# A change to a kernel

A Trainium2 kernel in raw Bass. Each change is traced through the code before it is run; then its result is given, and at the end why.

## The inputs

From the reference program:

~~~python
D_MODEL = 1024
BATCH = 1
SEQ = 2048
DEPTH = 1
DEC_BATCH = 8
DEC_SEQ = 4
PAST_LEN = 4096
PAGE_SIZE = 128
HEAD_DIM = 64
D_ATT = D_MODEL // 2
N_HEADS = D_ATT // HEAD_DIM
N_KV_HEADS = 2
IDX_HEADS = 4
IDX_DIM = 64
TOPK_MAX = 256
Q_BLOCK = 128
N_BUCKETS = 32
MAX_DISTANCE = 128
D_SSD = D_MODEL - D_ATT
SSD_HEAD_DIM = 64
SSD_HEADS = D_SSD // SSD_HEAD_DIM
SSD_GROUPS = 2
D_STATE = 64
CONV_W = 4
CONV_DIM = D_SSD + 2 * SSD_GROUPS * D_STATE
SSD_CHUNK = 128
N_EXPERT_GROUPS = 4
EXPERTS_PER_GROUP = 8
N_EXPERTS = N_EXPERT_GROUPS * EXPERTS_PER_GROUP
TOP_K_INNER = 2
D_EXPERT = D_MODEL // 2
ROW_BLOCK = 128
EPS = 1e-6
SPLIT_SIZES = (D_ATT, N_KV_HEADS * HEAD_DIM, N_KV_HEADS * HEAD_DIM, IDX_HEADS * IDX_DIM, IDX_DIM, IDX_HEADS, D_SSD, CONV_DIM, SSD_HEADS)
IN_DIM = D_ATT + 4 * N_KV_HEADS * HEAD_DIM // 2 + IDX_HEADS * IDX_DIM + IDX_DIM + IDX_HEADS + D_SSD + CONV_DIM + SSD_HEADS
kernel_name = 'hymba_dsa_ssd_hier_moe_step'
~~~

The reference program's inputs, by name, type and shape:

~~~text
x_prompt: float32 [1, 2048, 1024]
x_sample: float32 [8, 4, 1024]
cache_k: float32 [1, 320, 128, 2, 64]
cache_v: float32 [1, 320, 128, 2, 64]
cache_kidx: float32 [1, 320, 128, 64]
state_conv: float32 [1, 8, 3, 768]
state_ssm: float32 [1, 8, 8, 64, 64]
page_table: int32 [8, 32]
rel_bias: float32 [32, 8]
norm1_w: float32 [1, 1024]
w_in: float32 [1, 1024, 2380]
conv_w: float32 [1, 4, 768]
conv_b: float32 [1, 768]
dt_bias: float32 [1, 8]
a_log: float32 [1, 8]
d_skip: float32 [1, 8]
ssd_norm_w: float32 [1, 512]
w_out: float32 [1, 1024, 1024]
norm2_w: float32 [1, 1024]
w_router_group: float32 [1, 1024, 4]
b_router_group: float32 [1, 4]
w_router_expert: float32 [1, 1024, 32]
b_router_expert: float32 [1, 32]
w_gate: float32 [1, 32, 1024, 512]
w_up: float32 [1, 32, 1024, 512]
w_down: float32 [1, 32, 512, 1024]
norm_f_w: float32 [1024]
~~~

## The kernel

This version passes the check below. Parts that the changes do not touch are left out, as marked.

~~~python
from contextlib import ExitStack
import numpy as np
import concourse.bass as bass
from concourse import mybir
F32 = mybir.dt.float32
I32 = mybir.dt.int32
U32 = mybir.dt.uint32
BF16 = mybir.dt.bfloat16
ALU = mybir.AluOpType
ACT = mybir.ActivationFunctionType
AX = mybir.AxisListType
ds = bass.ds
# ... lines 13 to 15 left out
SEQ = 2048
# ... lines 17 to 32 left out
NEXP = 32
# ... lines 34 to 50 left out
MASKN = GW * (NG - 1)
# ... lines 52 to 110 left out
def picks():
# ... lines 112 to 122 left out
    p["row_of"] = (r[:, None] // 32 == c[None, :] // 32) & (r[:, None] % DEC_T == c[None, :] % DEC_T)
# ... lines 124 to 134 left out
class Alloc:
# ... lines 136 to 148 left out
    def sem(self, name):
        sem = self.nc.alloc_semaphore(name=f"{self.stage}_{name}")
        self.sems.append(sem)
        return sem
# ... lines 153 to 161 left out
SEARCH = ("sc", "U", "bits_i", "ub", "xb", "cand", "took", "lo16", "hi16", "cnt", "lim", "need", "low", "zero")
def search_state(a):
# ... lines 164 to 166 left out
    t.update({n: a.sb(n, [P, GROUP]) for n in ("cnt", "lim", "need", "low")})
    return t
def project(nc, io, keep):
    with Alloc(nc, "pj") as a:
# ... lines 171 to 192 left out
        sc, U, bits_i, ub, xb, cand, took, lo16, hi16, cnt, lim, need, low, zero = (keep["se"][n] for n in SEARCH)
        rb, rb31 = a.sb("rb", [BUCKETS, HEADS]), a.sb("rb31", [BUCKETS, HEADS])
        rl = U[:, 0:IDXH * 512].rearrange("p (h n) -> p h n", h=IDXH)
        hits = [U[:, n * (MASKN // 2):(n + 1) * (MASKN // 2)].bitcast(BF16) for n in range(GROUP)]
# ... lines 197 to 212 left out
        sc_ok, cand_ok, acnt_ok, mask_ok, mask_st = (a.sem(n) for n in ("sc_ok", "cand_ok", "acnt_ok", "mask_ok", "mask_st"))
# ... lines 214 to 231 left out
        def keys(h, s):
            return GW * h + P * (s + 1)
        def row_of(h, s):
            at = sum(keys(h, j) for j in range(s))
            return sc[:, at:at + keys(h, s)]
# ... lines 237 to 245 left out
        def _(sp):
# ... lines 247 to 264 left out
            def store_masks(h):
                for s in range(GROUP):
                    sp.wait_ge(mask_ok, GROUP * h + s + 1)
                    sp.dma_start(io["mask"][GROUP * h + s][:, 0:keys(h, s)], row_of(h, s)).then_inc(mask_st, 16)
# ... lines 269 to 359 left out
        def _(v):
            v.memset(ssq[:], 0.0).then_inc(normed, 1)
            v.memset(cnt[:], 0.0)
# ... lines 363 to 404 left out
            def index_scores(h, s):
                row = row_of(h, s)
# ... lines 407 to 413 left out
                        v.tensor_scalar(dst[:, P * s:wd], keep["before"], LOW, None, ALU.mult)
# ... lines 415 to 422 left out
            def count(h, tiles, op):
                for s in tiles:
                    v.tensor_scalar(hits[s][:, 0:keys(h, s)], row_of(h, s), cand[:, s:s + 1].bitcast(F32), None, op, ALU.add, accum_out=cnt[:, s:s + 1])
            def sign(h):
# ... lines 427 to 432 left out
                count(h, both, ALU.is_ge)
                for s in by_vector(h):
                    v.memset(lim[:, s:s + 1], float(keys(h, s) - TOPK))
                for s in by_scalar(h):
                    v.memset(lim[:, s:s + 1], float(keys(h, s) - 2 * TOPK))
                v.drain()
                v.tensor_scalar(xb[:], cnt[:], float(TOPK), -1.0, ALU.is_lt, ALU.mult)
                v.drain()
            def steps(h, k0, k1):
                for k in range(k0, k1):
                    v.scalar_tensor_tensor(cand[:], ub[:], bits_i[:, k:k + 1], xb[:], ALU.bitwise_or, ALU.bitwise_xor)
                    v.drain().then_inc(cand_ok, 1)
                    count(h, by_vector(h), ALU.is_lt)
                    v.drain()
                    v.wait_ge(acnt_ok, BITS * h + k + 1)
                    v.tensor_tensor(took[:], cnt[:], lim[:], ALU.is_le)
# ... lines 449 to 452 left out
            def masks(h):
# ... lines 454 to 457 left out
                count(h, by_scalar(h), ALU.is_gt)
                v.drain()
                v.tensor_scalar(took[:, mine], cnt[:, mine], float(TOPK), None, ALU.is_ge)
# ... lines 461 to 478 left out
                count(h, range(GROUP), ALU.is_gt)
                v.tensor_scalar(low[:], cand[:].bitcast(F32), 0.5 * LOW, None, ALU.max)
                v.drain()
                v.tensor_scalar(need[:], cnt[:], -1.0, float(TOPK), ALU.mult, ALU.add)
                v.drain()
                for s in range(GROUP):
                    n = keys(h, s)
                    drop_mask(v, row_of(h, s), cand[:, s:s + 1].bitcast(F32), need[:, s:s + 1], low[:, s:s + 1],
# ... lines 487 to 557 left out
        def _(act_e):
# ... lines 559 to 561 left out
            def squares(g, parts, subs):
                for s in range(subs):
                    act_e.drain()
                    act_e.wait_ge(x_in[s], 16 * g + 16)
                    act_e.activation(junk[0:parts, :], x[0:parts, s, :], ACT.Square, accum_out=ssq[0:parts, s:s + 1]).then_inc(sq, 1)
            def evac(g, m):
# ... lines 568 to 577 left out
                elif m == 4:
                    dst = keep["kT"][:, t0:t0 + GW]
                elif m < 7:
                    dst = qis[:, m - 5, :]
                elif m == 7:
# ... lines 583 to 606 left out
            def steps(h, k0, k1):
                for k in range(k0, k1):
                    act_e.wait_ge(cand_ok, BITS * h + k + 1)
                    for s in by_scalar(h):
                        act_e.activation(hits[s][:, 0:keys(h, s)], row_of(h, s), ACT.Sign, bias=cand[:, s:s + 1].bitcast(F32),
                                         scale=-1.0, accum_out=cnt[:, s:s + 1])
# ... lines 613 to 772 left out
def ssd_prompt(nc, io, keep):
    with Alloc(nc, "sp") as a:
# ... lines 775 to 777 left out
        after = a.sb("after", [P, P])
# ... lines 779 to 810 left out
        S = a.sb("S", [P, H2, HD])
# ... lines 812 to 899 left out
        def _(s):
# ... lines 901 to 922 left out
            def squares(c, b):
                for g in range(2):
# ... lines 925 to 927 left out
                    s.activation(junk[:], y[:, b, 4 * g:4 * g + 4, :], ACT.Square, accum_out=ssq[:, g:g + 1]).then_inc(sq_ok, 1)
# ... lines 929 to 1119 left out
def ssd_sample(nc, io, keep):
    with Alloc(nc, "sd") as a:
# ... lines 1122 to 1127 left out
        S = a.sb("S", [P, B8, 256])
# ... lines 1129 to 1132 left out
        sc, U, bits_i, ub, xb, cand, took, lo16, hi16, cnt, lim, need, low, zero = (keep["se"][n] for n in SEARCH)
        hits = [U[:, n * (MASKN // 2):(n + 1) * (MASKN // 2)].bitcast(BF16) for n in range(GROUP)]
# ... lines 1135 to 1146 left out
        par_in, prep_v, smalls, sums, rows_ok, seg_ok, s_turned, s_copied, exps, segexp, scaled, w_ok, yo_ok, yd_ok, st_ok, s_new, y_raw, sq_ok, ms_ok, pow_ok, y_ok, o_turned, o_copied, pick_in, pt_in, idx_ok, cand_ok, acnt_ok, y_half = (
            a.sem(n) for n in ("par_in", "prep_v", "smalls", "sums", "rows_ok", "seg_ok", "s_turned", "s_copied", "exps", "segexp",
                               "scaled", "w_ok", "yo_ok", "yd_ok", "st_ok", "s_new", "y_raw", "sq_ok", "ms_ok", "pow_ok", "y_ok", "o_turned",
                               "o_copied", "pick_in", "pt_in", "idx_ok", "cand_ok", "acnt_ok", "y_half"))
        block = a.block()
        def row_of(i):
            at = sum(search_keys(n) for n in range(i))
            return sc[:, at:at + search_keys(i)]
# ... lines 1155 to 1181 left out
        def _(s):
            def step(k):
                s.wait_ge(cand_ok, k + 1)
                for i in range(MINE, GROUP):
                    s.activation(hits[i][:, 0:search_keys(i)], row_of(i), ACT.Sign, bias=cand[:, i:i + 1].bitcast(F32), scale=-1.0, accum_out=cnt[:, i:i + 1])
# ... lines 1187 to 1201 left out
            step(0)
            for k in range(1, FIRST_STEPS):
                step(k)
            s.wait_ge(y_raw, 1)
            for g in range(2):
                s.drain()
                s.activation(junk[:], y[:, 4 * g:4 * g + 4, :], ACT.Square, accum_out=ssq[:, g:g + 1]).then_inc(sq_ok, 1)
# ... lines 1209 to 1212 left out
        def _(v):
            def begin(k):
                v.scalar_tensor_tensor(cand[:], ub[:], bits_i[:, LATE + k:LATE + k + 1], xb[:], ALU.bitwise_or, ALU.bitwise_xor)
                v.drain().then_inc(cand_ok, 1)
                for i in range(MINE):
                    v.tensor_scalar(hits[i][:, 0:search_keys(i)], row_of(i), cand[:, i:i + 1].bitcast(F32), None, ALU.is_lt, ALU.add, accum_out=cnt[:, i:i + 1])
                v.drain()
            def end(k):
                v.wait_ge(acnt_ok, k + 1)
                v.tensor_tensor(took[:], cnt[:], lim[:], ALU.is_le)
# ... lines 1223 to 1337 left out
def score_sample(nc, io, keep):
    with Alloc(nc, "ss") as a:
# ... lines 1340 to 1349 left out
        sc, U, bits_i, ub, xb, cand, took, lo16, hi16, cnt, lim, need, low, zero = (keep["se"][n] for n in SEARCH)
        hits = [U[:, n * (MASKN // 2):(n + 1) * (MASKN // 2)].bitcast(BF16) for n in range(GROUP)]
# ... lines 1352 to 1358 left out
        names = ("w_ok", "wp_ok", "wr_ok", "q_ok", "t_ok", "t_cp", "s_ok", "tail_ok", "r_ok", "tr_ok", "shw_ok", "sum_ok", "x_ok", "st", "cand_ok", "acnt_ok", "mask_ok", "mask_st")
        sm = {n: a.sem(n) for n in names}
        block = a.block()
        keys = search_keys
        def row_of(i):
            at = sum(keys(n) for n in range(i))
            return sc[:, at:at + keys(i)]
        iview = io["cache_kidx"].rearrange("l n (r k) d -> (l n r) (k d)", k=ROWK)
        @block.sync
        def _(sp):
            for n in range(2, 4):
                store_states(sp, io, keep, n)
            for i in range(GROUP):
                sp.wait_ge(sm["mask_ok"], i + 1)
                sp.dma_start(io["mask"][GROUP * G2 + i][:, 0:keys(i)], row_of(i)).then_inc(sm["mask_st"], 16)
# ... lines 1374 to 1381 left out
        def _(s):
            def steps(k0, k1):
                for k in range(k0, k1):
                    s.wait_ge(sm["cand_ok"], k + 1 - K0)
                    for i in range(MINE, GROUP):
                        s.activation(hits[i][:, 0:keys(i)], row_of(i), ACT.Sign, bias=cand[:, i:i + 1].bitcast(F32), scale=-1.0, accum_out=cnt[:, i:i + 1])
# ... lines 1388 to 1407 left out
        def _(v):
# ... lines 1409 to 1431 left out
            def count(tiles, op):
                for i in tiles:
                    v.tensor_scalar(hits[i][:, 0:keys(i)], row_of(i), cand[:, i:i + 1].bitcast(F32), None, op, ALU.add, accum_out=cnt[:, i:i + 1])
            def steps(k0, k1):
                for k in range(k0, k1):
                    v.scalar_tensor_tensor(cand[:], ub[:], bits_i[:, LATE + k:LATE + k + 1], xb[:], ALU.bitwise_or, ALU.bitwise_xor)
                    v.drain().then_inc(sm["cand_ok"], 1)
                    count(range(MINE), ALU.is_lt)
                    v.drain()
                    v.wait_ge(sm["acnt_ok"], k + 1 - K0)
                    v.tensor_tensor(took[:], cnt[:], lim[:], ALU.is_le)
# ... lines 1443 to 1445 left out
            def threshold():
# ... lines 1447 to 1449 left out
                count(range(MINE, GROUP), ALU.is_gt)
                v.drain()
                v.tensor_scalar(took[:, mine], cnt[:, mine], float(TOPK), None, ALU.is_ge)
# ... lines 1453 to 1468 left out
                count(range(GROUP), ALU.is_gt)
                v.tensor_scalar(low[:], cand[:].bitcast(F32), 0.5 * LOW, None, ALU.max)
                v.drain()
                v.tensor_scalar(need[:], cnt[:], -1.0, float(TOPK), ALU.mult, ALU.add)
                v.drain()
            def mask(i):
                n = keys(i)
                drop_mask(v, row_of(i), cand[:, i:i + 1].bitcast(F32), need[:, i:i + 1], low[:, i:i + 1],
# ... lines 1477 to 1521 left out
                        pe.matmul(M[:, 64:64 + T], shift(c), swt[:, c, :], start=(c == 0), stop=(c == B - 1))
                pe.wait_ge(sm["r_ok"], b + 1)
                for n in range(2):
                    mm = pe.matmul(X[:, n, :], shw[:, b, :], sw[:, b % 2, 512 * n:512 * n + 512], start=(b == 0), stop=(b == B - 1))
                if b + 1 < B:
                    mm.then_inc(sm["st"], 1)
                else:
                    mm.then_inc(sm["sum_ok"], 1)
def search_sign(v, count, cnt, ub, xb, cand):
    v.drain()
    v.memset(cand[:], 0)
    v.memset(ub[:], 0)
    v.drain()
    count(cand, ALU.is_ge)
    v.drain()
    v.tensor_scalar(xb[:], cnt[:], float(TOPK), -1.0, ALU.is_lt, ALU.mult)
    v.drain()
def search_bit(v, k, count, cnt, ub, xb, cand, took, bits_i, bits_f):
    v.scalar_tensor_tensor(cand[:], ub[:], bits_i[0:ub.shape[0], ds(k, 1)], xb[:], ALU.bitwise_or, ALU.bitwise_xor)
    v.drain()
    count(cand, ALU.is_ge)
    v.drain()
    v.tensor_scalar(took[:], cnt[:], float(TOPK), bits_f[0:ub.shape[0], ds(k, 1)], ALU.is_ge, ALU.mult)
    v.drain()
    v.tensor_tensor(ub[:], ub[:], took[:], ALU.bitwise_or)
    v.drain()
def search_end(v, ub, xb, cand):
    v.tensor_tensor(cand[:], ub[:], xb[:], ALU.bitwise_xor)
    v.drain()
def search_threshold(v, count, cnt, ub, xb, cand, took, bits_i, bits_f):
    search_sign(v, count, cnt, ub, xb, cand)
    with v.Fori(0, BITS) as k:
        search_bit(v, k, count, cnt, ub, xb, cand, took, bits_i, bits_f)
    search_end(v, ub, xb, cand)
def drop_mask(v, x, thr, need, low, eq, cum, zero):
    v.tensor_scalar(eq, x, thr, None, ALU.is_equal)
    v.drain()
    v.tensor_tensor_scan(cum, eq, zero, 0.0, ALU.add, ALU.add)
    v.drain()
    v.scalar_tensor_tensor(eq, cum, need, eq, ALU.is_gt, ALU.mult)
    v.drain()
    v.scalar_tensor_tensor(x, x, low, eq, ALU.is_lt, ALU.add)
    v.drain()
    v.tensor_scalar(x, x, NEG, None, ALU.mult)
    return v.drain()
def attend_prompt(nc, io, keep):
    with Alloc(nc, "ap") as a:
        PAIRS = 4
        bias = a.sb("bias", [P, HEADS, 2 * P])
        bits_i = a.sb("bits_i", [P, 2 * (BITS + 1)], I32)
        H = NG - 1
        sc = a.sb("sc", [P, sum(GW * H + P * (s + 1) for s in range(GROUP))])
        mk = a.sb("mk", [P, 2, MASKN])
        rl = a.sb("rl", [P, IDXH, 512])
        qs = a.sb("qs", [P, 2, 4, P])
        qi = a.sb("qi", [P, GROUP, 2, P])
        L = a.sb("L", [P, 2, 2, SEQ])
        PT = a.sb("PT", [P, 2, SEQ])
        zero = a.sb("zero", [P, 1])
        last = a.sb("last", [P, 2, 2, 512])
        m2 = a.sb("m2", [P, HEADS, SEQ // 512])
        nm = a.sb("nm", [P, HEADS])
        rs = a.sb("rs", [P, 2, HEADS])
        rr = a.sb("rr", [P, 2, HEADS])
        ost = a.sb("ost", [P, 2, 512])
        R = a.sb("R", [P, 512])
        ub, xb, cand, took = (a.sb(n, [P, GROUP], I32) for n in ("ub", "xb", "cand", "took"))
        lo16, hi16 = a.sb("lo16", [P, SHARE], I32), a.sb("hi16", [P, SHARE], I32)
        cnt, lim, need, low = (a.sb(n, [P, GROUP]) for n in ("cnt", "lim", "need", "low"))
        marks = a.sb("marks", [P, 2, SEQ])
        hits = [marks[:, n // 2, SEQ // 2 * (n % 2):SEQ // 2 * (n % 2) + SEQ // 2].bitcast(BF16) for n in range(GROUP)]
        SB = a.ps("SB", [P, 4, 512])
        TB = [a.ps(f"TB{n}") for n in range(2)]
        OB = a.ps("OB")
        CB = a.ps("CB")
        part, dcand, dtook = a.sb("part", [P, 1]), a.sb("dcand", [P, 1], I32), a.sb("dtook", [P, 1], I32)
        dub, dxb = keep["ub"], keep["xb"]
        par_in, relu_ok, sc_ok, near_ok, masked = (a.sem(n) for n in ("par_in", "relu_ok", "sc_ok", "near_ok", "masked"))
        mk_in = [a.sem(f"mk_in{i}") for i in range(2)]
        bias_in = [a.sem(f"bias_in{c}") for c in range(PAIRS)]
# ... lines 1602 to 1607 stand in the diff
        scaled = a.sem("scaled")
        att_st = [a.sem(f"att_st{i}") for i in range(2)]
        block = a.block()
        def keys(s):
            return GW * H + P * (s + 1)
        def row_of(s):
            at = sum(keys(j) for j in range(s))
            return sc[:, at:at + keys(s)]
        def mask_of(i):
            return mk[:, TILE.index(i) % 2, 0:P * (i + 1)] if i < GROUP * H else row_of(i - GROUP * H)
        def pieces(i):
            n = P * (i + 1)
            first = n % 512 or 512
            return [(0, first)] + [(o, 512) for o in range(first, n, 512)]
        def blocks(i):
            n = P * (i + 1)
            return [(o, min(512, n - o)) for o in range(0, n, 512)]
        def index_block(n):
            s, kc = n // NG, n % NG
            return s, kc, (GW if kc < H else P * (s + 1))
        TILE = tuple(range(8)) + tuple(range(8, TILES))
        piece0 = [PAIRS * sum(len(pieces(i)) for i in TILE[0:j]) for j in range(TILES + 1)]
        block0 = [2 * PAIRS * sum(len(blocks(i)) for i in TILE[0:j]) for j in range(TILES + 1)]
        order = [(j, c) for j in range(TILES) for c in range(PAIRS)]
        FIRST = GROUP * PAIRS
        def use_piece(j, c, p):
            q = piece0[j] + len(pieces(TILE[j])) * c + p
            u = PAIRS * j + c
            return q + 2 * min(u + 1, FIRST)
        def use_half(n, half):
            j, c = order[n]
            return piece0[j] + len(pieces(TILE[j])) * c + 2 * n + half
        def before(use):
            for n in range(FIRST):
                for half in range(2):
                    if use_half(n, half) == use:
                        return relu_ok, IDXH * n + 2 * half + 2
            for j, c in order:
                for p in range(len(pieces(TILE[j]))):
                    if use_piece(j, c, p) == use:
                        return ttr_ok, 2 * (piece0[j] + len(pieces(TILE[j])) * c + p + 1)
        BEGIN = FIRST - 1
        STEP0 = [0] * (BEGIN + 1)
        for u in range(BEGIN, len(order)):
            STEP0.append(min(STEP0[-1] + (2 if BEGIN + 2 <= u < BEGIN + 4 else 1), BITS))
        CUT = STEP0.index(BITS)
        SAMPLED = 36
        SUM0 = [0] * (SAMPLED + 1)
        for u in range(SAMPLED, len(order)):
            SUM0.append(SUM0[-1] + (2 if u >= len(order) - PAIRS else 1))
        assert SUM0[-1] == BITS + 1
        def search_steps(u):
            return range(STEP0[u], STEP0[u + 1])
        @block.sync
        def _(sp):
            def queries(j):
                i = TILE[j]
                if j >= 2:
                    sp.wait_ge(ttr_ok, 2 * piece0[j - 1])
                sp.dma_start(qs[:, j % 2], io["qT"][:, :, i * P:(i + 1) * P].rearrange("c p t -> p c t")).then_inc(q_in[j % 2], 16)
            def mask(j):
                i = TILE[j]
                if j >= 2:
                    sp.wait_ge(ttr_ok, 2 * piece0[j - 1])
                sp.dma_start(mk[:, j % 2, 0:P * (i + 1)], io["mask"][i][:, 0:P * (i + 1)]).then_inc(mk_in[j % 2], 16)
            def index_queries(s):
                i = GROUP * H + s
                sp.dma_start(qi[:, s], io["qiT"][:, :, i * P:(i + 1) * P].rearrange("c p t -> p c t")).then_inc(qi_in[s], 16)
            index_queries(0)
            queries(0)
            mask(0)
            for c in range(PAIRS):
                for h in (c, c + PAIRS):
                    sp.dma_start(bias[:, h, :], io["skew"][h, 0:P * 383].rearrange("(q c) -> q c", c=383)[:, 127:383]).then_inc(bias_in[c], 16)
            sp.dma_start(bits_i[:], io["bitrow"]).then_inc(par_in, 16)
            for s in range(1, GROUP):
                index_queries(s)
            for j in range(1, TILES):
                queries(j)
                if TILE[j] < GROUP * H:
                    mask(j)
        @block.gpsimd
        def _(pool):
            def nearest(u):
                j, c = order[u]
                i = TILE[j]
                o, w = pieces(i)[-1]
                near = min(w, 2 * P)
                if c == 0:
                    if i < GROUP * H:
                        pool.wait_ge(mk_in[j % 2], 16 * (j // 2 + 1))
                    else:
                        pool.wait_ge(masked, i - GROUP * H + 1)
                if u < PAIRS:
                    pool.wait_ge(bias_in[c], 32)
                if u >= 2:
                    j2, c2 = order[u - 2]
                    pool.wait_ge(ttr_ok, 2 * (piece0[j2] + len(pieces(TILE[j2])) * (c2 + 1)))
                for e in range(2):
                    if w > near:
# ... lines 1708 to 1713 stand in the diff
            def inverse_in(j):
                pool.wait_ge(rr_st, 16 * (j + 1))
                if j:
                    pool.wait_ge(scaled, j)
                both = io["rrT"][j].rearrange("(g c) q -> g (c q)", g=KVH)
                for g in range(KVH):
                    pool.dma_start(R[HD * g:HD * g + HD, :], both[g:g + 1, :].to_broadcast([HD, 512])).then_inc(r_in, 16)
            def scale(j):
                i = TILE[j]
                pool.wait_ge(r_in, 32 * (j + 1))
                pool.wait_ge(ost_ok, j + 1)
                pool.tensor_tensor(ost[:, j % 2, :], ost[:, j % 2, :], R[:], ALU.mult).then_inc(scaled, 1)
                pool.wait_ge(scaled, j + 1)
                pool.dma_start(io["attT"][:, :, i * P:(i + 1) * P].rearrange("c p t -> p c t"),
                               ost[:, j % 2, :].rearrange("p (c t) -> p c t", c=PAIRS)).then_inc(att_st[j % 2], 16)
# ... lines 1729 to 1734 stand in the diff
                    inverse_in(j - 1)
                if j and c == 3:
# ... lines 1737 to 1742 stand in the diff
            pool.wait_ge(att_st[0], 16 * TILES // 2)
            pool.wait_ge(att_st[1], 16 * TILES // 2)
        @block.scalar
        def _(s_):
            def positive(n):
                w = index_block(n)[2]
                for h in range(IDXH):
                    u = use_half(n, h // 2)
                    s_.wait_ge(s_ok, 2 * u + h % 2 + 1)
                    if n:
                        s_.wait_ge(sc_ok, IDXH * (n - 1) + h + 1)
                    s_.activation(rl[:, h, 0:w], SB[:, 2 * (u % 2) + h % 2, 0:w], ACT.Relu).then_inc(relu_ok, 1)
            def count(i):
                s_.activation(hits[i][:, 0:keys(i)], row_of(i), ACT.Sign, bias=cand[:, i:i + 1].bitcast(F32),
                              scale=-1.0, accum_out=cnt[:, i:i + 1])
            def output(j):
                s_.wait_ge(pv_ok, 2 * PAIRS * (j + 1))
                if j >= 2:
                    s_.wait_ge(att_st[j % 2], 16 * (j // 2))
                s_.activation(ost[:, j % 2, :], OB[:], ACT.Copy).then_inc(ost_ok, 1)
            def turned(u, e):
                j, c = order[u]
                for k, (o, w) in enumerate(blocks(TILE[j])):
                    t = block0[j] + (2 * c + e) * len(blocks(TILE[j])) + k
                    s_.wait_ge(tp_ok, t + 1)
                    if e == 0 and k == 0 and u:
                        s_.wait_ge(pv_ok, 2 * u)
                    s_.activation(PT[:, e, o:o + w], TB[t % 2][:, 0:w], ACT.Copy).then_inc(pt_ok, 1)
            positive(0)
            for u, (j, c) in enumerate(order):
                n = P * (TILE[j] + 1)
                for e in range(2):
                    s_.wait_ge(nm_ok, 2 * u + e + 1)
                    if c == 0 and e == 0 and j >= 2:
                        s_.wait_ge(rr_ok, j - 1)
                    h = c + PAIRS * e
                    s_.activation(L[:, u % 2, e, 0:n], L[:, u % 2, e, 0:n], ACT.Exp, bias=nm[:, h:h + 1],
                                  accum_out=rs[:, j % 2, h:h + 1]).then_inc(exp_ok, 1)
                if c == 0 and j:
                    output(j - 1)
                if u + 1 < FIRST:
                    positive(u + 1)
                for step in search_steps(u)[1:]:
                    s_.wait_ge(cand_ok, step + 1)
                    count(2)
                    count(3)
                    s_.drain().then_inc(acnt_ok, 1)
                turned(u, 0)
                ahead = search_steps(u + 1)[0:1] if u + 1 < len(order) else []
                for step in ahead:
                    s_.wait_ge(cand_ok, step + 1)
                    count(2)
                turned(u, 1)
                for step in ahead:
                    count(3)
                    s_.drain().then_inc(acnt_ok, 1)
            output(TILES - 1)
        @block.vector
        def _(v):
            v.memset(zero[:], 0.0)
            v.memset(dcand[:], 0)
            v.memset(dub[:], 0)
            v.memset(cand[:], 0)
            v.memset(ub[:], 0)
            for s in range(GROUP):
                v.memset(lim[:, s:s + 1], float(keys(s) - (TOPK if s < MINE else 2 * TOPK)))
            def index_scores(n):
                s, kc, w = index_block(n)
                dst = row_of(s)[:, GW * kc:GW * kc + w]
                if kc == H:
                    if s:
                        v.memset(dst[:, 0:P * s], 0.0)
                    v.tensor_scalar(dst[:, P * s:w], keep["before"], LOW, None, ALU.mult)
                for h in range(IDXH):
                    weight = keep["widx"][:, GROUP * H + s, h:h + 1]
                    v.drain()
                    v.wait_ge(relu_ok, IDXH * n + h + 1)
                    if kc < H and h == 0:
                        v.tensor_scalar(dst, rl[:, h, 0:w], weight, None, ALU.mult).then_inc(sc_ok, 1)
                    else:
                        v.scalar_tensor_tensor(dst, rl[:, h, 0:w], weight, dst, ALU.mult, ALU.add).then_inc(sc_ok, 1)
                v.drain()
            def count(tiles, op):
                for s in tiles:
                    v.tensor_scalar(hits[s][:, 0:keys(s)], row_of(s), cand[:, s:s + 1].bitcast(F32), None, op, ALU.add, accum_out=cnt[:, s:s + 1])
            def sign():
                v.wait_ge(par_in, 16)
                v.drain()
                v.tensor_scalar(xb[:], cnt[:], float(TOPK), -1.0, ALU.is_lt, ALU.mult)
                v.drain()
# ... lines 1833 to 1839 stand in the diff
                v.drain()
                v.scalar_tensor_tensor(ub[:], took[:], bits_i[:, BITS + 1 + step:BITS + 2 + step], ub[:], ALU.logical_shift_left, ALU.bitwise_or)
                v.drain()
            def threshold():
                mine = slice(MINE, GROUP)
                v.tensor_tensor(cand[:], ub[:], xb[:], ALU.bitwise_xor)
                v.drain()
                count(range(MINE, GROUP), ALU.is_gt)
                v.drain()
                v.tensor_scalar(took[:, mine], cnt[:, mine], float(TOPK), None, ALU.is_ge)
                v.tensor_scalar(lo16[:], ub[:, mine], 0xFFFF, None, ALU.bitwise_and)
                v.tensor_scalar(hi16[:], ub[:, mine], 16, None, ALU.logical_shift_right)
                v.drain()
                v.tensor_tensor(lo16[:], lo16[:], took[:, mine], ALU.add)
                v.drain()
                v.tensor_scalar(took[:, mine], lo16[:], 16, None, ALU.logical_shift_right)
                v.tensor_scalar(lo16[:], lo16[:], 0xFFFF, None, ALU.bitwise_and)
                v.drain()
                v.tensor_tensor(hi16[:], hi16[:], took[:, mine], ALU.add)
                v.drain()
                v.tensor_scalar(hi16[:], hi16[:], 16, None, ALU.logical_shift_left)
                v.drain()
                v.tensor_tensor(ub[:, mine], hi16[:], lo16[:], ALU.bitwise_or)
                v.drain()
                v.tensor_tensor(cand[:, mine], ub[:, mine], xb[:, mine], ALU.bitwise_xor)
                v.drain()
                count(range(GROUP), ALU.is_gt)
                v.tensor_scalar(low[:], cand[:].bitcast(F32), 0.5 * LOW, None, ALU.max)
                v.drain()
                v.tensor_scalar(need[:], cnt[:], -1.0, float(TOPK), ALU.mult, ALU.add)
                v.drain()
            def mask_part(s, part):
                x, n = row_of(s), keys(s)
                eq, cum = marks[:, 0, 0:n], marks[:, 1, 0:n]
                if part == 0:
                    v.tensor_scalar(eq, x, cand[:, s:s + 1].bitcast(F32), None, ALU.is_equal)
                    v.drain()
                    v.tensor_tensor_scan(cum, eq, bc(zero[:], [P, n]), 0.0, ALU.add, ALU.add)
                elif part == 1:
                    v.scalar_tensor_tensor(eq, cum, need[:, s:s + 1], eq, ALU.is_gt, ALU.mult)
                elif part == 2:
                    v.scalar_tensor_tensor(x, x, low[:, s:s + 1], eq, ALU.is_lt, ALU.add)
                else:
                    v.tensor_scalar(x, x, NEG, None, ALU.mult).then_inc(masked, 1)
                v.drain()
            def count_sampled():
                v.tensor_scalar(rl[:].rearrange("p h n -> p (h n)")[:, 0:SEG], keep["xs"][:], dcand[:].bitcast(F32), None, ALU.is_ge, ALU.add, accum_out=part[:]).then_inc(part_ok, 1)
            def sign_sampled():
                v.wait_ge(sum_ok, 1)
                v.tensor_scalar(dxb[:], CB[:, 0:1], float(TOPK), -1.0, ALU.is_lt, ALU.mult)
                v.drain()
            def candidate_sampled(step):
                v.scalar_tensor_tensor(dcand[:], dub[:], bits_i[:, step:step + 1], dxb[:], ALU.bitwise_or, ALU.bitwise_xor)
                v.drain()
                count_sampled()
            def settle_sampled(step):
                v.wait_ge(sum_ok, step + 2)
                v.tensor_scalar(dtook[:], CB[:, 0:1], float(TOPK), keep["bit_f"][:, step:step + 1], ALU.is_ge, ALU.mult)
                v.drain()
                v.tensor_tensor(dub[:], dub[:], dtook[:], ALU.bitwise_or)
                v.drain()
            def inverse(j):
                v.wait_ge(exp_ok, 2 * PAIRS * (j + 1))
                if j >= 2:
                    v.wait_ge(rr_st, 16 * (j - 1))
                v.reciprocal(rr[:, j % 2, :], rs[:, j % 2, :]).then_inc(rr_ok, 1)
            def sampled(n):
                if n == 0:
                    count_sampled()
                elif n == 1:
                    sign_sampled()
                    candidate_sampled(0)
                else:
                    settle_sampled(n - 2)
                    candidate_sampled(n - 1)
            def pair(j, c):
                u, i = PAIRS * j + c, TILE[j]
                mask = mask_of(i)
                if c == 0 and i < GROUP * H:
                    v.wait_ge(mk_in[j % 2], 16 * (j // 2 + 1))
                todo = pieces(i)
                for p, (o, w) in enumerate(todo):
                    use = use_piece(j, c, p)
                    for e in range(2):
                        h = c + PAIRS * e
                        added = mask[:, o:o + w]
                        if p + 1 == len(todo):
                            v.wait_ge(near_ok, 2 * u + e + 1)
                            added = last[:, u % 2, e, 0:w]
                        v.wait_ge(s_ok, 2 * use + e + 1)
                        v.tensor_tensor_reduce(L[:, u % 2, e, o:o + w], SB[:, 2 * (use % 2) + e, 0:w],
                                               added, 1.0, -3.0e38, ALU.add, ALU.max,
                                               m2[:, h, p:p + 1]).then_inc(ttr_ok, 1)
                        v.drain()
# ... lines 1934 to 1943 stand in the diff
            for u, (j, c) in enumerate(order):
                if SUM0[u + 1] > SUM0[u]:
                    sampled(SUM0[u])
                pair(j, c)
                if u + 1 < FIRST:
                    index_scores(u + 1)
                    if u % PAIRS == PAIRS - 2:
                        count((u // PAIRS,), ALU.is_ge)
# ... lines 1952 to 1958 stand in the diff
                        candidate(step + 1)
                if u + 1 == BEGIN:
                    sign()
                    candidate(0)
                if c == 0 and j:
                    inverse(j - 1)
                if u == CUT:
                    threshold()
                if CUT < u <= GROUP * H * PAIRS - 1:
                    for part_ in range(4):
                        if part_ * (GROUP * H * PAIRS - 1 - CUT) // 4 == u - CUT - 1:
                            mask_part(0, part_)
                if GROUP * H <= j < TILES - 1:
                    mask_part(j + 1 - GROUP * H, c)
            settle_sampled(BITS - 1)
            inverse(TILES - 1)
        @block.tensor
        def _(pe):
            ident = keep["ident"]
            def free(use):
                if use >= 2:
                    pe.wait_ge(*before(use - 2))
            def index_half(n, half):
                s, kc, w = index_block(n)
                use = use_half(n, half)
                if kc == 0 and half == 0:
                    pe.wait_ge(qi_in[s], 16)
                free(use)
                for h in (2 * half, 2 * half + 1):
                    hs = slice(HD * (h % 2), HD * (h % 2) + HD)
                    pe.matmul(SB[:, 2 * (use % 2) + h % 2, 0:w], qi[hs, s, h // 2, :], keep["kiT"][hs, GW * kc:GW * kc + w],
                              start=True, stop=True).then_inc(s_ok, 1)
            def scores(j, c, p):
                use = use_piece(j, c, p)
                if c == 0 and p == 0:
                    pe.wait_ge(q_in[j % 2], 16 * (j // 2 + 1))
                free(use)
                o, w = pieces(TILE[j])[p]
                for e in range(2):
                    hs = slice(HD * e, HD * e + HD)
                    pe.matmul(SB[:, 2 * (use % 2) + e, 0:w], qs[hs, j % 2, c, :], keep["kT"][hs, o:o + w], start=True, stop=True).then_inc(s_ok, 1)
            def turn(j, c, e, k):
                u = PAIRS * j + c
                every = blocks(TILE[j])
                o, w = every[k]
                t = block0[j] + (2 * c + e) * len(every) + k
                if k == 0:
                    pe.wait_ge(exp_ok, 2 * u + e + 1)
                if t >= 2:
                    pe.wait_ge(pt_ok, t - 1)
                for at in range(0, w, P):
                    mm = pe.transpose(TB[t % 2][:, at:at + P], L[:, u % 2, e, o + at:o + at + P], ident)
                mm.then_inc(tp_ok, 1)
            def values(j, c):
                i = TILE[j]
                if c == 0 and j:
                    pe.wait_ge(ost_ok, j)
                for kb in range(i + 1):
                    if kb % 4 == 0:
                        pe.wait_ge(pt_ok, block0[j] + (2 * c + 1) * len(blocks(i)) + kb // 4 + 1)
                    for e in range(2):
                        mm = pe.matmul(OB[HD * e:HD * e + HD, P * c:P * c + P], keep["V"][:, kb, HD * e:HD * e + HD],
                                       PT[:, e, P * kb:P * kb + P], start=(kb == 0), stop=(kb == i))
                        if kb == i:
                            mm.then_inc(pv_ok, 1)
            def sum_sampled(n):
                pe.wait_ge(part_ok, n)
                pe.matmul(CB[:, 0:1], keep["same_row"], part[:], start=True, stop=True).then_inc(sum_ok, 1)
            index_half(0, 0)
            index_half(0, 1)
            for p in range(len(pieces(TILE[0]))):
                scores(0, 0, p)
            for u, (j, c) in enumerate(order):
                ahead = [(order[u + 1], p) for p in range(len(pieces(TILE[order[u + 1][0]])))] if u + 1 < len(order) else []
                turns = [(e, k) for e in range(2) for k in range(len(blocks(TILE[j])))]
                if u + 1 < FIRST:
                    index_half(u + 1, 0)
                    index_half(u + 1, 1)
                for (j2, c2), p in ahead[0:2]:
                    scores(j2, c2, p)
# ... lines 2039 to 2053 left out
def attend_sample(nc, io, keep):
    with Alloc(nc, "as") as a:
# ... lines 2056 to 2078 left out
        cand = a.sb("cand", [P, 1], I32)
# ... lines 2080 to 2131 left out
        def _(s):
# ... lines 2133 to 2136 left out
            for b in range(B):
# ... lines 2138 to 2145 left out
                s.activation(L[:, 0:PSEG], SB[:].rearrange("p b n -> p (b n)"), ACT.Exp, bias=nm[:], accum_out=rs2[:, 0:1])
                s.activation(L[:, PSEG:SEG], M[:, 0:T], ACT.Exp, bias=nm[:], accum_out=rs2[:, 1:2])
# ... lines 2148 to 2157 left out
        def _(v):
# ... lines 2159 to 2162 left out
            v.tensor_scalar(cum[:], x[:], cand[:].bitcast(F32), None, ALU.is_gt, ALU.add, accum_out=part[:]).then_inc(sm["cnt_ok"], 1)
# ... lines 2164 to 2167 left out
            v.tensor_scalar(eq[:], x[:], cand[:].bitcast(F32), None, ALU.is_equal, ALU.add, accum_out=part[:]).then_inc(sm["cnt_ok"], 1)
# ... lines 2169 to 2175 left out
            v.scalar_tensor_tensor(x[:], x[:], low[:], eq[:], ALU.is_lt, ALU.add)
# ... lines 2177 to 2179 left out
            v.tensor_tensor(msel[:], bc(pick[:, PK["row_of"][0]:PK["row_of"][1]].unsqueeze(1), [P, B, P]), bc(pick[:, PK["seq"][0]:PK["seq"][1]].unsqueeze(2), [P, B, P]), ALU.mult)
# ... lines 2181 to 2310 left out
def mix_out(nc, io, keep):
    with Alloc(nc, "mo") as a:
# ... lines 2313 to 2340 left out
        cnt, nb, incl, base, zero32 = (a.sb(n, [P, NEXP]) for n in ("cnt", "nb", "incl", "base", "zero32"))
# ... lines 2342 to 2360 left out
        def over_steps(eng, step):
            step(0, 0, True, False, False)
            step(1, 1, True, True, False)
            with eng.Fori(0, TILES // 2 - 2) as j:
                for par in range(2):
                    step(2 * j + 2 + par, par, True, True, True)
            step(NT - 3, 0, True, True, True)
            step(NT - 2, 1, True, True, True)
            step(NT - 1, 0, True, True, True)
            step(NT, 1, False, True, True)
            step(NT + 1, 0, False, False, True)
# ... lines 2372 to 2436 left out
        def _(s):
            def step(t, par, project, turn, route):
# ... lines 2439 to 2443 left out
                if route:
# ... lines 2445 to 2447 left out
                    s.activation(gexp[0:rows, :], lg[0:rows, 0:8], ACT.Exp, bias=ngm[0:rows, :], accum_out=gsum[0:rows, :]).then_inc(sm["gx_ok"], 1)
                    s.wait_ge(sm["d_ok"], u + 1)
                    s.activation(ex[0:rows, :], ex[0:rows, :], ACT.Exp).then_inc(sm["ex_ok"], 1)
                if project:
                    rows = rows_of(t)
                    s.wait_ge(sm["h_ok"], t + 1)
                    s.activation(junk[0:rows, :], xr[0:rows, par, :], ACT.Square, accum_out=ssq[0:rows, :]).then_inc(sm["sq_ok"], 1)
                s.drain()
            over_steps(s, step)
        @block.vector
        def _(v):
# ... lines 2459 to 2519 left out
            def step(t, par, project, turn, route):
# ... lines 2521 to 2549 left out
            over_steps(v, step)
# ... lines 2551 to 2590 left out
        def _(pe):
# ... lines 2592 to 2602 left out
            def step(t, par, project, turn, route):
# ... lines 2604 to 2628 left out
                elif route:
# ... lines 2630 to 2636 left out
            over_steps(pe, step)
# ... lines 2638 to 2657 left out
        pgu, ph, py = a.ps("pgu"), a.ps("ph"), a.ps("py")
# ... lines 2659 to 2797 left out
def combine(nc, io, keep):
    with Alloc(nc, "co") as a:
# ... lines 2800 to 2840 left out
        def _(s):
# ... lines 2842 to 2846 left out
            for t in range(NT):
# ... lines 2848 to 2851 left out
                s.activation(junk[r, :], h[r, n, :], ACT.Square, accum_out=ssq[r, n:n + 1]).then_inc(sq_ok, 1)
# ... lines 2853 to 2991 left out
~~~

## The check

Each version is built for the chip and then run in the instruction-level simulator with its race detector on. The run must end, and the outputs must be finite and agree with the reference within bounds. A version can fail by a data race, a semaphore race, a deadlock, NaN or inf, wrong values, a read of memory that it has not written, or a refusal by the build. The simulator fills memory that was never written with NaN and refuses most reads of bytes that still belong to an earlier tile.

## Change 1, to the kernel above

~~~diff
--- before.py
+++ after.py
@@ -1602,6 +1602,7 @@
         qi_in = [a.sem(f"qi_in{s}") for s in range(GROUP)]
         q_in = [a.sem(f"q_in{i}") for i in range(2)]
         cand_ok, acnt_ok, part_ok, sum_ok = (a.sem(n) for n in ("cand_ok", "acnt_ok", "part_ok", "sum_ok"))
+        marked, folded, folds_read = (a.sem(n) for n in ("marked", "folded", "folds_read"))
         s_ok, ttr_ok, nm_ok, exp_ok, tp_ok, pt_ok, pv_ok, rr_ok, ost_ok = (
             a.sem(n) for n in ("s_ok", "ttr_ok", "nm_ok", "exp_ok", "tp_ok", "pt_ok", "pv_ok", "rr_ok", "ost_ok"))
         rr_st, r_in = a.sem("rr_st"), a.sem("r_in")
@@ -1708,6 +1709,14 @@
                         pool.tensor_copy(last[:, u % 2, e, 0:w - near], mask_of(i)[:, o:o + w - near])
                     pool.tensor_tensor(last[:, u % 2, e, w - near:w], mask_of(i)[:, o + w - near:o + w],
                                        bias[:, c + PAIRS * e, 2 * P - near:2 * P], ALU.add).then_inc(near_ok, 1)
+            def fold(step):
+                pool.wait_ge(cand_ok, step + 1)
+                if step:
+                    pool.wait_ge(folds_read, step)
+                pool.tensor_scalar(hits[0][:, 0:keys(0)], row_of(0), cand[:, 0:1].bitcast(F32), None, ALU.is_lt).then_inc(marked, 1)
+                pool.wait_ge(marked, step + 1)
+                pool.tensor_tensor(hits[0][:, 0:keys(0) // 2], hits[0][:, 0:keys(0) // 2], hits[0][:, keys(0) // 2:keys(0)],
+                                   ALU.add).then_inc(folded, 1)
             def inverse_out(j):
                 pool.wait_ge(rr_ok, j + 1)
                 pool.dma_start(io["rrT"][j].rearrange("h q -> q h"), rr[:, j % 2, :], allow_slow_non_contiguous=True).then_inc(rr_st, 16)
@@ -1729,6 +1738,8 @@
             nearest(0)
             nearest(1)
             for u, (j, c) in enumerate(order):
+                for step in search_steps(u)[0:1]:
+                    fold(step)
                 if j and c == 1:
                     inverse_out(j - 1)
                 if j and c == 2:
@@ -1737,6 +1748,8 @@
                     scale(j - 1)
                 if u + 2 < len(order):
                     nearest(u + 2)
+                for step in search_steps(u)[1:]:
+                    fold(step)
             inverse_out(TILES - 1)
             inverse_in(TILES - 1)
             scale(TILES - 1)
@@ -1833,7 +1846,12 @@
             def candidate(step):
                 v.scalar_tensor_tensor(cand[:], ub[:], bits_i[:, step:step + 1], xb[:], ALU.bitwise_or, ALU.bitwise_xor)
                 v.drain().then_inc(cand_ok, 1)
+            def count_folds(step):
+                v.wait_ge(folded, step + 1)
+                v.tensor_scalar(hits[1][:, 0:keys(0) // 2], hits[0][:, 0:keys(0) // 2], 0.0, None, ALU.add, ALU.add,
+                                accum_out=cnt[:, 0:1]).then_inc(folds_read, 1)
             def settle(step):
+                count_folds(step)
                 v.drain()
                 v.wait_ge(acnt_ok, step + 1)
                 v.tensor_tensor(took[:], cnt[:], lim[:], ALU.is_le)
@@ -1934,10 +1952,8 @@
                         if p + 1 == len(todo):
                             v.tensor_reduce(nm[:, h:h + 1], m2[:, h, 0:len(todo)], AX.X, ALU.max, negate=True).then_inc(nm_ok, 1)
                     if search_steps(u):
-                        if len(todo) == 1:
-                            count((0, 1), ALU.is_lt)
-                        elif p < 2:
-                            count((p,), ALU.is_lt)
+                        if p == 0:
+                            count((1,), ALU.is_lt)
                     if p == 1 and SUM0[u + 1] == SUM0[u] + 2:
                         sampled(SUM0[u] + 1)
             index_scores(0)
@@ -1952,7 +1968,7 @@
                 for step in search_steps(u)[1:]:
                     settle(step - 1)
                     candidate(step)
-                    count((0, 1), ALU.is_lt)
+                    count((1,), ALU.is_lt)
                 for step in search_steps(u)[-1:]:
                     settle(step)
                     if step + 1 < BITS:
~~~

### Trace

1. Hunks in order.
 - Three semaphores: `marked`, `folded`, `folds_read`.
 - GpSimd gains `fold(step)`: it reads `row_of(0)` and `cand[:, 0:1]`, writes `hits[0]`, and adds its upper half into its lower half.
 - The GpSimd loop calls `fold` for the first step of `u` at the top and for later steps after `nearest(u + 2)`.
 - VectorE gains `count_folds(step)`: it reads the lower half of `hits[0]`, writes the lower part of `hits[1]` and `cnt[:, 0:1]`. `settle` calls it first.
 - In `pair`, `count((0, 1))` or `count((p,))` becomes `count((1,), ALU.is_lt)` at `p == 0`.
 - In the later-step loop, `count((0, 1))` becomes `count((1,))`.

2. Shapes. SEQ is 2048 and the pieces of 512 with `kc < H` columns of GW agree with NG = 4, GW = 512, H = 3, GROUP = 4. So `keys(0)` = 1536 + 128 = 1664, its half is 832, and `keys(1)` = 1792. `hits[0]` is `marks[:, 0, 0:1024]` seen as 2048 bf16; `hits[1]` is `marks[:, 0, 1024:2048]`. All slices fit, and `hits[0]` and `hits[1]` do not overlap. No new SBUF is allocated.

3. Operand legality. Are the GpSimd operands allowed? Everything is SBUF, no PSUM. `tensor_scalar` takes a [P, 1] fp32 pointer; `tensor_tensor` adds bf16 to bf16 elementwise. The values are 0, 1 or 2, exact in bf16, and the sum goes into fp32 `cnt`. `count_folds` uses the same `op, ALU.add, accum_out` form as `count`, with `0.0` and ADD. The count equals the number of keys below the candidate, which is what `lim` expects for tiles 0 and 1. Values hold.

4. `fold` against itself. The add reads what the compare wrote: `pool.wait_ge(marked, step + 1)` closes it, which meets the Trainium skill's GPSIMD engine page, where consecutive Pool instructions do not order the cores. The next compare overwrites `hits[0]`: `pool.wait_ge(folds_read, step)` means the VectorE read of step-1 is complete, and that read followed `folded`. At step 0, the previous writer of `hits[0]` is VectorE's `count((0,), ALU.is_ge)` at u = 2; `cand_ok` comes from a later `v.drain()`. Ordered.

5. `cand` and `row_of(0)`. Could `candidate(step + 1)` overwrite `cand` while GpSimd reads it? `settle(step)` runs first and waits `folded >= step + 1`, after the compare. `row_of(0)` is finished by u = 3 and next written by `mask_part(0, 2)`, after CUT. Safe. In `threshold`, `count(range(GROUP))` rewrites `hits[0]` after every `folded` wait. No gap there either.

6. Deadlock. FIRST = 16, BEGIN = 15, so `candidate(0)` is issued at u = 14 and `search_steps(15)` = {0}. GpSimd at the top of u = 15 has already issued `nearest(16)`; its wait needs VectorE only through pair 14. It then waits `cand_ok >= 1`, issued at the end of u = 14, before any wait on `folded`. At u = 17 there are two steps: 2, then 3. VectorE does pair 17, `settle(2)`, `candidate(3)`, `count((1,))`, `settle(3)`. GpSimd does `fold(2)`, `nearest(19)` (waiting on pair 17's `ttr_ok`), then `fold(3)` (waiting `cand_ok >= 4`). `near_ok` for pair 17 was issued at u = 15. `inverse_out`, `inverse_in` and `scale` between them wait on work of the previous tile or on `output(j - 1)` at c = 0, which does not need the present fold. After CUT there are no folds. No cycle.

7. Semaphore counts. `marked` and `folded` each rise one per step from GpSimd alone, `folds_read` one per step from VectorE alone. The values match the thresholds.

8. `hits[1]` now has two VectorE writers per step: `count((1,), ALU.is_lt)` over 0:1792 and `count_folds` over 0:832. Are they separated? Take u = 15: j = 3, i = 3, n = 512, one piece. In `pair` the last `v.drain()` printed precedes `tensor_reduce`; then comes `count((1,))`. The sampled part does not run (p is 0), and `u + 1 < FIRST` is 16 < 16, false. The later-step loop is empty. Next is `settle(0)`: `count_folds(0)`, whose only guard is `v.wait_ge(folded, 1)`. The `v.drain()` of `settle` stands after it.

9. Does the `folded` wait imply that `count((1,))` finished? `folded` follows `marked`, which follows `cand_ok`, raised by a drain before `count((1,))`. It says nothing of `count((1,))`, which increments no semaphore. So two consecutive VectorE instructions write the same 832 bf16 of `hits[1]` with no drain or completion wait between.

10. Does that matter on one engine? The VectorE page states that the drain after an op is a start-to-start gap and not a data-visibility fence, and measures stale same-engine read-after-write; for write-after-write it says nothing direct. The kernel's own practice is informative: in `ssd_sample`, `s.drain()` stands before each `activation(junk[:], ...)`, where the two trips share only the scratch write to `junk`, with distinct `ssq` columns. `project` drains before each `junk` write too. The old `count((0, 1))` wrote disjoint `hits`, so this pair did not exist before.

11. Other trips. At u = 16, i = 4, n = 640, two pieces: the p = 1 work includes `v.drain()` after `count((1,))`, which separates the first step's writers. At u = 17 and 18 the second step has `count((1,))` directly followed by `settle(step)`, so the overlap recurs. `hits[1]` contents are never read for results, so values would survive; the overlapping scratch writes are the issue.

12. Weighing. Synchronisation between GpSimd and VectorE is complete, shapes and values hold, no deadlock appears. The one open place is the undrained pair of writes to `hits[1]`, first met at u = 15 on every schedule. The forecast is a data race reported there; a pass remains possible if in-order writes of one engine count as ordered.

Verdict before the run: it fails with a data race (chance of passing: 34 in 100).

### Result

The version failed with a data race.

~~~text
RaceCondition: Single-core race (core 0)
WRITE(ap_marks) without proper synchronization with prior op WRITE(ap_marks) which is DVE instruction #1389, but this WRITE is only synchronized with DVE instructions through #1387.
Prior Instruction I-9221 : DVE TensorScalarPtr out=[dt.bfloat16@ap_marks_set+2048:[[8192, 128], [1, 1792]], dt.float32@ap_cnt_set+1:[[4, 128], [1, 1]]] in=[dt.float32@ap_sc_set+1664:[[7424, 128], [1, 1792]], dt.float32@ap_cand_set+1:[[4, 128], [1, 1]]] op0=AluOpType.is_lt reverse0=False op1=AluOpType.add reverse1=False apply_transpose=False is_tensor_scalar_addr=False is_scalar_tensor_tensor=False is_tensor_tensor_scan=False negate_second_output=False 
Current Instruction I-9223 : DVE TensorScalarPtr wait:S[ap_folded]>=1 out=[dt.bfloat16@ap_marks_set+2048:[[8192, 128], [1, 832]], dt.float32@ap_cnt_set:[[4, 128], [1, 1]]] in=[dt.bfloat16@ap_marks_set:[[8192, 128], [1, 832]], 0] op0=AluOpType.add reverse0=False op1=AluOpType.add reverse1=False apply_transpose=False is_tensor_scalar_addr=False is_scalar_tensor_tensor=False is_tensor_tensor_scan=False negate_second_output=False  update:S[ap_folds_read]++1
~~~

## Trying a fix

Steps 8 and 9 found this fault. I-9221 is `count((1,), ALU.is_lt)`, 1792 wide, DVE #1389; I-9223 is `count_folds`, 832 wide, synchronised only through #1387. Its `folded` wait misses #1389. Step 11's later-step site needs the same drain.

~~~diff
--- before.py
+++ after.py
@@ -1848,4 +1848,5 @@
                 v.drain().then_inc(cand_ok, 1)
             def count_folds(step):
+                v.drain()
                 v.wait_ge(folded, step + 1)
                 v.tensor_scalar(hits[1][:, 0:keys(0) // 2], hits[0][:, 0:keys(0) // 2], 0.0, None, ALU.add, ALU.add,
~~~

The drain completes `count((1,), ALU.is_lt)` before `count_folds` writes `hits[1]`, for the first step and the later steps alike. The drain that `settle` already has separates the next writer. No semaphore count or buffer changes, and the drain waits only on earlier VectorE work, so no cycle is added. The remaining risk is a GpSimd or value fault that the race hid; the printed waits on `cand_ok`, `marked`, `folded` and `folds_read` appear complete. Chance of passing: 88 in 100.

The patched version passed the check.

The pass confirms that a completion point between `count((1,), ALU.is_lt)` and `count_folds` was all that the check asked for; the patched version was not run on a chip. The patch orders the two writes at first and later steps with one line, though no output depends on that order. The added drain is redundant on tiles of two or more pieces, where `pair` drains after the count when `search_steps(u)` has one step.

## Why change 1 failed

The deciding rule is the message's: on VectorE a write must be synchronized with the prior write to its bytes, even one of the same engine. Before the change, `count((0, 1))` wrote two disjoint `hits`, and the drain in `settle` stood before the next step's count.

By the code, both outputs are scratch that is overwritten before any read, and the counts go to separate `cnt` columns, so the values do not depend on the order of the two writes. The Trainium skill's Vector engine page measures stale read-after-write on one engine.

The trace in hindsight. The forecast was right, by the true cause. Steps 8 and 9 decided it. The result settles the doubt of step 12: the checker does not take in-order writes of VectorE as ordered. Step 10 rested on the kernel's habit of draining before `junk`, an inference that the message confirms. The repeats at u = 17 and 18 in step 11 are not shown by the failing run, whose message names one pair only; in the patched version the drain inside `count_folds` stands at those places too.

To carry over. When a new instruction on an engine borrows a scratch area for an output nobody reads, find the last writer of those bytes on the same engine and the drain or completion wait between them; a semaphore that branched off before that writer does not cover it.
